# A change to a kernel

A Trainium2 kernel in raw Bass. Each change is traced through the code before it is run; then its result is given, and at the end why.

## The inputs

From the reference program:

~~~python
D_MODEL = 1024
BATCH = 1
SEQ = 256
DEPTH = 2
MLSTM_INNER = 2 * D_MODEL
MLSTM_HEADS = 4
MLSTM_HEAD_DIM = MLSTM_INNER // MLSTM_HEADS
MLSTM_CONV = 4
QKV_BLOCK = 4
MLSTM_CHUNK = 128
S5_GROUP = 16
S5_GROUPS = D_MODEL // S5_GROUP
S5_STATE = 64
S5_CHUNK = 128
DT_MIN = 0.001
DT_MAX = 0.1
D_FF = 2816
N_EXPERTS = 8
TOP_K = 2
N_EVEN = (DEPTH + 1) // 2
N_ODD = DEPTH // 2
DEEPNORM_ALPHA = (2 * DEPTH) ** 0.25
DEEPNORM_BETA = (8 * DEPTH) ** -0.25
LN_EPS = 1e-5
GRID_W = 64
CTX_LEN = 256
N_MIXERS = 3
EPS = 1e-6
ROPE_BASE = 10000.0
Q_BLOCK = 128
N_MOD = 6
MLA_HEADS = 8
MLA_NOPE = 128
MLA_ROPE = 64
MLA_V = 128
MLA_Q_RANK = 384
MLA_KV_RANK = 256
HG_HEADS = 8
HG_DK = D_MODEL // HG_HEADS
HG_DV = D_MODEL // HG_HEADS
HG_CHUNK = 64
DF_HEADS = 8
DF_DQK = D_MODEL // (2 * DF_HEADS)
DF_DV = 2 * DF_DQK
D_FF_2 = -(-(8 * D_MODEL) // (3 * 256)) * 256
N_MLA = (DEPTH + N_MIXERS - 1) // N_MIXERS
N_HG = (DEPTH + N_MIXERS - 2) // N_MIXERS
N_DF = DEPTH // N_MIXERS
def setup_inputs(seed=0):
    out = dict(first_inputs(seed))
    for name, value in second_inputs(seed + 1).items():
        if name != "x":
            out[name + "_2"] = value
    return out
def setup_inputs(seed=0):
    import zlib
    import numpy as np
    out = dict(_drawn_inputs(seed))
    spreads = {}
    factors = {'ada_b': 3.279,
     'ln_mix_g': 2.729,
     'ln_mix_b': 2.83,
     'ln_ffn_g': 2.924,
     'ln_ffn_b': 2.824,
     'mlstm_conv_b': 6.962,
     'mlstm_norm_w': 8.0,
     'mlstm_skip': 8.0,
     's5_lambda_re': 64.0,
     's5_lambda_im': 40.512,
     's5_b_re': 64.0,
     's5_b_im': 64.0,
     's5_c_re': 46.016,
     's5_c_im': 64.0,
     's5_log_dt': 55.424,
     's5_b_glu': 6.132,
     'norm1_w_2': 7.053,
     'norm2_w_2': 6.452,
     'mla_q_norm_w_2': 8.0,
     'mla_kv_norm_w_2': 8.0,
     'mla_qn_w_2': 8.0,
     'mla_qr_w_2': 8.0,
     'mla_kn_w_2': 8.0,
     'mla_kr_w_2': 8.0,
     'hg_o_norm_w_2': 27.082}
    for name, (base, spread) in spreads.items():
        noise = np.random.default_rng([zlib.crc32(name.encode()), seed]).standard_normal(out[name].shape)
        drawn = base * np.exp(spread * noise) if base else spread * noise
        out[name] = jnp.asarray(drawn.astype(out[name].dtype))
    for name, factor in factors.items():
        out[name] = (out[name] * factor).astype(out[name].dtype)
    return out
~~~

## The kernel

This version passes the check below. Parts that the changes do not touch are left out, as marked.

~~~python
from contextlib import ExitStack
import numpy as np
import concourse.bass as bass
from concourse import mybir
P = 128
F32 = mybir.dt.float32
ALU = mybir.AluOpType
ACT = mybir.ActivationFunctionType
AX = mybir.AxisListType
D = 1024
T = 256
DC = D // P
# ... lines 13 to 22 left out
FC = FF // P
FSTEPS = FC // 2
NE = 8
SLOTS = 96
QUADS = NE * FC // 4
# ... lines 28 to 33 stand in the diff
ATT_SCALE = (NOPE + ROPE) ** -0.5
RING = 6
SLOT = 2048
NB = 4
BANK = 512
LEVELS = [1, 2, 4, 8, 16, 32, 64]
ADA_STEPS = {"a": 4, "b": 20, "c": 24}
ADA_BATCH = {"a": 32, "b": 32, "c": 12}
# ... lines 42 to 47 stand in the diff
    def put(name, a):
        full = np.zeros((P, a.shape[1]), np.float32)
        full[: a.shape[0]] = a
# ... lines 51 to 59 left out
    put("before", np.tile((np.arange(NE)[None] < np.arange(NE)[:, None]).reshape(1, -1), (P, 1)))
    rows = T // 64
    row = np.repeat(np.arange(rows, dtype=np.float32), 64)
    col = np.tile(np.arange(64, dtype=np.float32), rows)
# ... lines 64 to 68 left out
    rot = np.zeros((ROPE, ROPE), np.float32)
# ... lines 70 to 77 left out
        same = p[:, None] // (2 * b) == p[None] // (2 * b)
# ... lines 79 to 82 left out
    where, at = {}, 0
# ... lines 84 to 87 left out
def reserve(counts):
    first, n = {}, 0
    for name, k in counts:
        first[name] = n
# ... lines 92 to 100 left out
def expert_tiles():
    order, late = [], None
    for q in range(QUADS + 1):
        if q < QUADS:
            order.append(("gate_up", q, 0))
            if late is not None:
                order.append(("down", late, 1))
                late = None
            order += [("gate_up", q, i) for i in range(1, 4)]
        if q:
            order.append(("down", q - 1, 0))
            if two_experts(q - 1):
                late = q - 1
# ... lines 114 to 139 left out
def attention_sequence(scores_first):
    seq = [("S", 0, k, 0) for k in range(3)]
    for j in range(AH // 2):
        for k in range(3):
# ... lines 144 to 148 left out
            seq += scores + turned if scores_first else turned + scores
            if k == 2:
# ... lines 151 to 164 stand in the diff
def build_program(nc, w, const, out):
    _, cols = shape_constants()
    tile_of, job_of = reserve(TILES), reserve(JOBS)
    with ExitStack() as ctx:
        signals = {}
        def S(name):
            if name not in signals:
                signals[name] = ctx.enter_context(nc.semaphore(name))
            return signals[name]
        def sb(name, shape, scope=ctx):
            return scope.enter_context(nc.sbuf_tensor(name, shape, F32))
        loaded = [S(f"slot_loaded{i}") for i in range(RING)]
        tile_begun = S("tile_begun")
        bank_full = [S(f"bank_full{i}") for i in range(NB)]
        bank_out = [S(f"bank_out{i}") for i in range(NB)]
        psum = ctx.enter_context(nc.psum_tensor("psum", [P, 8, BANK], F32))
        ring = sb("ring", [P, RING, SLOT])
        cst = sb("cst", [P, const.shape[1] - 2 * P])
        par = sb("par", [P, 5 * P])
        xT = sb("xT", [P, DC, T])
        mod = sb("mod", [P, 4, 48, 2])
        mod1 = sb("mod1", [P, 4, 48, 2])
# ... lines 187 to 191 left out
        one = sb("one", [P, 3])
# ... lines 193 to 195 left out
        def c_(name):
            a, b = cols[name]
            return cst[:, a:b]
# ... lines 199 to 210 left out
        def wait_free(pe, j, it=None, per=0):
            if it is not None or j // NB > 0:
                pe.wait_ge(bank_out[j % NB], val(j // NB, it, per // NB))
        def wait_full(eng, j, it=None, per=0):
            eng.wait_ge(bank_full[j % NB], val(j // NB + 1, it, per // NB))
        def full(ins, j):
            ins.then_inc(bank_full[j % NB], 1)
        def out_of(ins, j):
            ins.then_inc(bank_out[j % NB], 1)
        def wait_out(eng, j, it=None, per=0):
            eng.wait_ge(bank_out[j % NB], val(j // NB + 1, it, per // NB))
        def bank(j):
            return psum[:, j % NB, :]
# ... lines 224 to 243 left out
        def ada_rows(stage, b):
            return min(ADA_BATCH[stage], ADA_STEPS[stage] - b * ADA_BATCH[stage])
# ... lines 246 to 249 left out
        act_in = sb("act_in", [P, DC, T])
        first = ctx.enter_context(ExitStack())
        xm = sb("xm", [P, IC, T + 4], first)
        zs = sb("zs", [P, IC, T], first)
        work = ExitStack()
# ... lines 255 to 262 left out
        prow_at, prow_dmas, n_rows = {}, [], 0
        def rows_of(name, ap, width=P):
# ... lines 265 to 299 left out
        def col(name, k=0, n=1):
            a = prow_at[name] + k
            return par[:, a:a + n]
        order_ = sb("order", [P, 2, P], first)
        earlier, slots = order_[:, 0], order_[:, 1]
# ... lines 305 to 325 left out
        ffn_bufs = {"ffn0": (hid, sil)}
        work = ExitStack()
# ... lines 328 to 354 stand in the diff
        lg = sb("lg", [P, 8, 2, NE], work)
        cmp_ = sb("cmp_", [P, 2, 2, NE, NE], work)
# ... lines 357 to 365 left out
        u_tok = zs[:, 8:16].rearrange("p c t -> p (c t)").rearrange("p (a d) -> p a d", a=2)
# ... lines 367 to 379 left out
        ctxT = sb("ctxT", [P, DC, T], second)
        norm_gain = sb("norm_gain", [P, DC, 2], second)
        halves = (xT, ctxT)
        work = ExitStack()
# ... lines 384 to 389 left out
        kr = sb("kr", [P, 1, T2], work)
# ... lines 391 to 419 left out
        work = ExitStack()
# ... lines 421 to 431 left out
        N_GATE_UP = 2 * FSTEPS
# ... lines 433 to 457 left out
        work = ExitStack()
# ... lines 459 to 492 left out
        work = ExitStack()
# ... lines 494 to 534 left out
        def _(sp):
# ... lines 536 to 542 left out
            def load_cols(t, mat, n0, n, k0=0, kc=DC, it=None, per=0):
                src = mat[k0 * P:(k0 + kc) * P].rearrange("(c p) n -> p c n", p=P)[:, :, bass.ds(n0, n)]
                load(t, kc * n, [("p (c n) -> p c n", dict(c=kc))], src, it, per)
# ... lines 546 to 548 left out
            def ada(t0, mat, n0, tiles):
                def body(it, j):
                    s = step_of(it, j // 2, 3)
                    load_cols(t0 + j, mat, s * BANK + n0, BANK, k0=4 * (j % 2), kc=4, it=it, per=6)
                for j in range(6):
                    body(None, j)
                if tiles // 6 >= 2:
                    with sp.Fori(1, tiles // 6) as it:
                        for j in range(6):
                            body(it, j)
                for j in range(tiles - tiles % 6, tiles):
                    body(None, j)
            def ffn(t0, gate, up, down, steps=FSTEPS):
                def pair(t, s, it):
                    e = s // FSTEPS if steps > FSTEPS else 0
                    for i, mat in enumerate((gate, up)):
                        rows = mat[bass.ds(e * D, D)] if steps > FSTEPS else mat
                        load_cols(t + i, rows, (s % FSTEPS) * 256, 256, it=it, per=6)
# ... lines 567 to 579 left out
                ada(tile_of["ada_a"], w["ada_w"][0], 0, 8)
            def stage_mlstm():
                t0 = tile_of["m_in"]
# ... lines 583 to 590 left out
                ada(tile_of["ada_b"], w["ada_w"][0], 8 * 256, 16)
                ada(tile_of["ada_b"] + 16, w["ada_w"][1], 0, 24)
                t0 = tile_of["m_out"]
                for j in range(8):
                    load_cols(t0 + j, w["mlstm_w_out"][0], 256 * (j % 4), 256, k0=8 * (j // 4))
            def stage_ffn0():
                w13 = w["ffn_w13"][0]
                ffn(tile_of["ffn0"], w13[:, 0:FF], w13[:, FF:2 * FF], w["ffn_w2"][0])
# ... lines 599 to 610 stand in the diff
                    e, c = chunk_at(q, g0)
                    src = w13[e, 2 * i * P:2 * (i + 1) * P].rearrange("(k p) (u n) -> p k u n", p=P, u=2)
# ... lines 613 to 652 left out
            def by_quarters(t0, l):
# ... lines 654 to 658 left out
                for i in range(12):
                    k0 = 4 * (i % 6)
# ... lines 661 to 696 left out
        def _(pe):
            def mm_pair(t, j, src, kc=DC, start=True, stop_=True, it=None, per_t=0, per_j=0, width=256, before=None):
                wait_tile(pe, t, it, per_t)
                wait_free(pe, j, it, per_j)
                tile = ring[:, t % RING, :]
                for n in range(2):
                    for k in range(kc):
                        if before is not None and n == 0:
                            before(k)
                        last = pe.matmul(bank(j)[:, n * T:(n + 1) * T],
                                         tile[:, k * width + n * P:k * width + (n + 1) * P], src(k),
                                         start=start and k == 0, stop=stop_ and k == kc - 1)
                        if n == 0 and k == 0:
                            last.then_inc(tile_begun, 1)
                full(last, j)
# ... lines 712 to 716 left out
            def turn(j, srcs, rows=P):
                wait_free(pe, j)
                for i, src in enumerate(srcs):
                    n = src.shape[0]
                    m = src.free_size()
                    last = pe.transpose(bank(j)[0:m, i * P:i * P + n], src, ident[0:n, 0:n])
                full(last, j)
            def ada_step(stage, s, n):
                held, batch = (csil_one, csil_two)[n - 1], ADA_BATCH[stage]
                r = s % batch
                ends = r == batch - 1 or s == ADA_STEPS[stage] - 1
                if s == 0:
# ... lines 729 to 735 stand in the diff
                        wait_tile(pe, t + k // 4)
                    g = 32 * (k % 4)
                    last = pe.matmul(psum[g:g + width, 6, :], held[:, k, at:at + width],
# ... lines 739 to 744 left out
            def ada_columns(stage, b, n):
                rows = n * ada_rows(stage, b)
                pe.wait_ge(S("mod_rows_out"), ADA_COUNT[stage] + b)
                for m in range(4):
                    at = ADA_AT[stage] + 4 * n * ADA_BATCH[stage] * b + m * rows
                    last = pe.matmul(psum[:, 7, at:at + rows], mod_rows[:, m * P:(m + 1) * P], c_("pick")[:, 0:rows],
                                     start=True, stop=True)
                last.then_inc(S("mods_full"), 1)
# ... lines 753 to 767 left out
            def half_sums(j, src, t0, t1):
                for c in range(DC):
                    g = 32 * (c % 4)
                    last = pe.matmul(bank(j)[g:g + 32, t0:t1], ones[:, 0:32], src(c), start=c < 4, stop=c >= 4,
                                     skip_group_check=True)
# ... lines 773 to 849 left out
            def stage_mlstm():
                for j in range(16):
                    mm_pair(tile_of["m_in"] + j, in_job(j), lambda k: act_in[:, k],
                            before=(lambda k: pe.wait_ge(S("mlstm_in_ready"), k + 1)) if j == 0 else None)
# ... lines 854 to 946 left out
                        t, j = tile_of["m_out"] + 4 * half + g, job_of["m_out"] + g
# ... lines 948 to 962 left out
                layer_norm(0, lambda g: wait_out(pe, job_of["m_out"] + g))
            def stage_ffn0():
# ... lines 965 to 972 stand in the diff
                            turn(job_of["s_cT"] + g, [ctok[:, g // 2, 4 * (g % 2) + i].rearrange("p d s -> p (d s)")
                                                      for i in range(4)])
                ffn("ffn0", FSTEPS, lambda k: pe.wait_ge(S("ffn0_in_ready"), k + 1), turn_b_or_c)
# ... lines 976 to 1022 stand in the diff
                    for n in range(2):
                        for k in range(k0, k1):
# ... lines 1025 to 1033 left out
                read_out(DC - 1)
                for i in (1, 2):
# ... lines 1036 to 1043 stand in the diff
                wait_free(pe, j)
                for a in range(2):
# ... lines 1046 to 1065 left out
                for g in range(4):
                    wait_out(pe, job_of["u_tok"] + g)
# ... lines 1068 to 1640 left out
        def _(act):
# ... lines 1642 to 1654 left out
            def mod_rows_out(stage, b=0):
                act.wait_ge(S("ada_full"), ADA_COUNT[stage] + b)
                act.activation(mod_rows, psum[:, 6, :], ACT.Copy).then_inc(S("mod_rows_out"), 1)
# ... lines 1658 to 1673 left out
            def stage_prep():
# ... lines 1675 to 1677 left out
                act.activation(csil_one[:, :, 31:32], col("c", 0, DC)[:, :, None], ACT.Silu).then_inc(S("csil_ready"), 1)
# ... lines 1679 to 1684 left out
            def stage_mlstm():
# ... lines 1686 to 1693 left out
                for c in range(IC):
                    act.wait_ge(S("conv_sum_ready"), c + 1)
                    act.activation(xc[:, c], xc[:, c], ACT.Silu, bias=col("mlstm_conv_b", c)).then_inc(S("conv_ready"), 1)
# ... lines 1697 to 1708 left out
                act.activation(gate_rows[0:NH, 2], gate_rows[0:NH, 2], ACT.Ln, bias=one[0:NH, 0:1]).then_inc(S("ln_f_ready"), 1)
# ... lines 1710 to 1715 left out
                for h in range(NH):
                    for s in range(2):
                        act.wait_ge(S("decay_sum_ready"), 2 * h + s + 1)
                        act.activation(decay[:, s], decay[:, s], ACT.Exp, bias=cT[:, s, h:h + 1]).then_inc(S("decay_ready"), 1)
# ... lines 1720 to 1733 left out
            def s5_exponentials():
                act.wait_ge(S("s5_in"), 9 * 16)
                act.activation(sv[:, 0], sv[:, 0], ACT.Exp).then_inc(S("dt_ready"), 1)
# ... lines 1737 to 1741 left out
            def stage_ffn0():
                act.wait_ge(S("ffn0_in_ready"), 1)
                act.dma_start(router_w[:], w["moe_router"][0].rearrange("(c p) e -> p c e", p=P)).then_inc(S("s5_in"), 16)
                for i, name in enumerate(("s5_b_re", "s5_b_im")):
                    act.dma_start(bmat[:, i], w[name][0].rearrange("(j g) p h -> (g p) j h", g=2)).then_inc(S("s5_in"), 16)
# ... lines 1747 to 1751 left out
                for g in range(2):
                    act.dma_start(sv[g * SP_:(g + 1) * SP_, 0], log_dt[g:g + 1].broadcast_to([SP_, NPAIR]),
# ... lines 1754 to 1763 stand in the diff
                    j = job_of["s_cT"] + g
                    wait_full(act, j)
                    out_of(act.activation(cmT[:, g // 2, 4 * (g % 2):4 * (g % 2) + 4],
                                          bank(j).rearrange("p (c s) -> p c s", s=P), ACT.Copy), j)
# ... lines 1768 to 1787 stand in the diff
                    for n in range(2):
                        last = act.activation(sil[:, i % 2, n], bank(j)[:, n * T:(n + 1) * T], ACT.Sigmoid,
                                              bias=col("s5_b_glu", DC + 2 * i + n))
                    out_of(last, j)
                layer_norm(2)
            def stage_moe():
# ... lines 1794 to 1799 left out
                def few_tokens():
                    for g in range(16):
                        act.wait_ge(S("gathered"), g + 1)
                        act.activation(xe[:, g // 2, (g % 2) * 4 * SLOTS:(g % 2 + 1) * 4 * SLOTS],
                                       psum[:, g % 4, 0:4 * SLOTS], ACT.Copy).then_inc(S("gathered_out"), 1)
# ... lines 1805 to 1809 left out
                    def y_out(e):
# ... lines 1811 to 1853 left out
                wait_out(act, job_of["ctxT"] + 3)
                act.activation(rms_sq[:, :, T:T2], ctxT[:], ACT.Square).then_inc(S("ctx_sq_ready"), 1)
# ... lines 1856 to 1870 left out
            def stage_mla():
# ... lines 1872 to 1899 left out
                for kind, j, k, i in ATTN_ACT:
# ... lines 1901 to 1911 left out
                    elif kind == "T":
# ... lines 1913 to 1919 left out
                        act.activation(dst, src, ACT.Copy).then_inc(S("probT_out"), 1)
# ... lines 1921 to 2038 left out
        def _(dve):
# ... lines 2040 to 2053 left out
            def ada(stage, l, c0, s0, steps):
                dve.wait_ge(S("mods_full"), ADA_COUNT[stage])
                at, rows, c1 = ADA_AT[stage], ada_rows(stage, 0), c0 + 4 * steps
                bias = col(f"ada_b{l}", c0, c1 - c0).rearrange("p (s m) -> p s m", m=4)
                src = psum[:, 7, at:at + 4 * rows].rearrange("p (m s) -> p s m", m=4)[:, s0:s0 + steps]
                dst = mod[:, l, c0:c1, 0].rearrange("p (s m) -> p s m", m=4)
                dve.tensor_tensor(dst, src, bias, ALU.add)
                dve.drain()
                dve.tensor_scalar(mod1[:, l, c0:c1, 0], mod[:, l, c0:c1, 0], 1.0, None, ALU.add)
                dve.drain()
# ... lines 2064 to 2271 left out
            def s5_parameters():
                dt, th, lam, mag, kk, sn, hs, den, ar, ai, kr, ki, cs, t1 = (sv[:, i] for i in range(14))
                lr, li = col("lam_re", 0, NPAIR), col("lam_im", 0, NPAIR)
                def step(*a):
                    dve.tensor_tensor(*a)
                    dve.drain()
                def step_s(*a):
                    dve.tensor_scalar(*a)
                    dve.drain()
# ... lines 2281 to 2294 left out
                dve.tensor_scalar(hs, sn, 0.5, None, ALU.mult).then_inc(S("theta_ready"), 1)
# ... lines 2296 to 2307 left out
                step(kr, kr, t1, ALU.add)
                step(kr, kr, den, ALU.mult)
                step(ki, ai, lr, ALU.mult)
# ... lines 2311 to 2316 stand in the diff
                dve.drain()
                dve.tensor_copy(csil_two[:, :, 22:24], csil[:, :, 0:2]).then_inc(S("csil_two_ready"), 1)
                hidden_steps("ffn0", FSTEPS, s5_parameters)
                affine(0, "ffn", 1, 0)
                dve.wait_ge(S("rot_ready"), 1)
# ... lines 2322 to 2381 stand in the diff
                        last = dve.scalar_tensor_tensor(res[:, 2 * i + n], bank(j)[:, n * T:(n + 1) * T],
                                                        col("s5_b_glu", 2 * i + n), sil[:, i % 2, n], ALU.add, ALU.mult)
# ... lines 2384 to 2751 left out
            def stage_ffn3():
# ... lines 2753 to 2772 left out
                def gate_up_quads(n):
# ... lines 2774 to 2782 left out
                    dve.wait_ge(S("gate_silu_ready"), FSTEPS + 8 + i + 1)
# ... lines 2784 to 2818 left out
        def _(pool):
            def bc(v, n):
                return v[:, :, None].broadcast_to([P, v.shape[1], n])
            def step(*a):
                pool.tensor_tensor(*a)
                pool.drain()
# ... lines 2825 to 2837 left out
            for h in range(NH):
# ... lines 2839 to 2858 stand in the diff
                fr, fi = (a[:, :, n - 1:n].broadcast_to([P, a.shape[1], n]) for a in to[0:2])
                cos_to, sin_to = to[2], to[3]
                step(cos_to, er, fr, ALU.mult)
                step(tmp, ei, fi, ALU.mult)
                step(cos_to, cos_to, tmp, ALU.subtract)
                step(sin_to, er, fi, ALU.mult)
# ... lines 2865 to 2899 stand in the diff
                    st = nstat[:, m % 2]
# ... lines 2901 to 3005 left out
    table, _ = shape_constants()
# ... lines 3007 to 3012 left out
~~~

## The check

Each version is built for the chip and then run in the instruction-level simulator with its race detector on. The run must end, and the outputs must be finite and agree with the reference within bounds. A version can fail by a data race, a semaphore race, a deadlock, NaN or inf, wrong values, a read of memory that it has not written, or a refusal by the build. The simulator fills memory that was never written with NaN and refuses most reads of bytes that still belong to an earlier tile. The race detector takes semaphore waits and drains, with what follows from them, as order. Queue order serves between TensorE's matmuls and transposes, except in the row-tile case below; on another engine it does not order a compute instruction's write after an earlier compute instruction's read, whatever the distance. It also counts as data races, when nothing orders them, two engines on one PSUM bank and 32-partition quadrant, reads included; two matmuls from different row tiles of one tiling mode into one bank and quadrant; and two Pool instructions in which different Q7 cores both read or both write the same 16 partitions, the cores being counted from each operand's start partition. A wait on an engine's compute instruction covers its earlier compute instructions. Most reads of SBUF or PSUM bytes last written under another tensor's name are refused, padding included.

## Change 1, to the kernel above

~~~diff
--- before.py
+++ after.py
@@ -28,6 +28,8 @@
 SG, SP_, SH = 64, 64, 16
 SL = T
 NPAIR = SG // 2
+SB = SL // 2
+NUNIT = NPAIR // 2
 AH = 8
 NOPE, ROPE = 128, 64
 QR, KVR = 384, 256
@@ -42,6 +44,7 @@
 ADA_COUNT = {"a": 1, "b": 2, "c": 3}
 ADA_AT = {"a": 0, "b": 16, "c": 0}
 EARLY_Z = 2
+GLU_ADA = {3: (18, 19), 4: (20,), 5: (21,), 6: (22, 23)}
 def shape_constants():
     p = np.arange(P)
     parts = {}
@@ -151,14 +154,15 @@
                 seq.append(("O", j, 0, 0))
     return seq + [("O", AH // 2 - 1, 0, 1)]
 ATTN_PE, ATTN_ACT = attention_sequence(True), attention_sequence(False)
-TILES = [("ada_a", 8), ("m_in", 16), ("ada_b", 40), ("m_out", 8), ("ffn0", 3 * FSTEPS), ("ada_c", 48), ("glu", 8),
+TILES = [("ada_a", 8), ("m_in", 16), ("ada_b", 40), ("m_out", 8), ("ffn0", 3 * FSTEPS), ("ada_c", 36), ("glu", 3), ("ada_c18", 4), ("glu3", 1),
+         ("ada_c20", 2), ("glu4", 1), ("ada_c21", 2), ("glu5", 1), ("ada_c22", 4), ("glu6", 2),
          ("moe", 3 * FSTEPS * NE), ("mla_in", 3), ("mla_uq", 4), ("mla_ukv", 2), ("mla_o", 4),
          ("ffn2", 34), ("hg_z", 8), ("hg_q", 4), ("hg_i", 4), ("hg_g", 4), ("hg_o", 4),
          ("ffn3", 34)]
 JOBS = [("params", 1), ("xT", 4), ("late_params", 4), ("m_in", 8 + EARLY_Z), ("m_fold", 4), ("m_z", 8 - EARLY_Z), ("m_qk", 16), ("m_fsel", 1),
         ("m_v", 8), ("m_cT", 1), ("m_rows", NH), ("m_head", 4 * NH),
-        ("m_out", 4), ("ln0", 4), ("ffn0", 2 * FSTEPS - 2), ("s_bT", 4), ("ffn0_last", 2), ("s_cT", 4), ("ln1", 4),
-        ("s_pair", NPAIR), ("glu", 8), ("ln2", 4), ("router", 1), ("u_tok", 4), ("places", 1), ("ctxT", 4), ("ln3", 4), ("rms0", 3),
+        ("m_out", 4), ("ln0", 4), ("ffn0", 2 * FSTEPS - 2), ("s_bT", 8), ("ffn0_last", 2), ("s_cT", 4), ("ln1", 4),
+        ("s_unit", NUNIT), ("glu", 8), ("ln2", 4), ("router", 1), ("u_tok", 4), ("places", 1), ("ctxT", 4), ("ln3", 4), ("rms0", 3),
         ("mla_seq", len(MLA_SEQ) - AH // 2), ("mla_o", 8), ("rms1", 3),
         ("rms2", 3), ("hg_q", 4), ("hg_i", 8), ("hg_g0", 1),
         ("hg_g1", 1), ("hg_wk", 8), ("hg_g2", 1), ("hg_state", 4), ("hg_g3", 1), ("hg_sums", 1), ("hg_spread", 4), ("hg_o", 4), ("rms3", 3)]
@@ -328,27 +332,37 @@
         bT = sb("bT", [P, 2, DC, P], work)
         ctok = sb("ctok", [P, 2, DC, 2, SP_], work)
         cmT = sb("cmT", [P, 2, DC, P], work)
-        rot = sb("rot", [P, 2, 2, NPAIR, SL // 2], work)
+        rot = sb("rot", [P, 2, NPAIR, SB], work)
         sv = sb("sv", [P, 14, NPAIR], work)
         csil_two = sb("csil_two", [P, DC, 46], work)
+        abT = sb("abT", [P, 2, DC, P], work)
+        caT = sb("caT", [P, 2, DC, P], work)
+        abpad = sb("abpad", [P, 2, DC, P], work)
+        bmat = sb("bmat", [P, 2, NPAIR, SH], work)
+        direct = sb("direct", [P, DC, 2 * SH], work)
         work.close()
-        late = rot[:, 1].rearrange("p k j t -> p (k j t)")
-        bmat = late[:, 0:2 * NPAIR * SH].rearrange("p (i j h) -> p i j h", i=2, h=SH)
-        bbar = late[:, 2 * NPAIR * SH:4 * NPAIR * SH].rearrange("p (i j h) -> p i j h", i=2, h=SH)
         gT = zs[:, 8:16]
         bpad = gT.rearrange("p c t -> p (c t)").rearrange("p (i c s) -> p i c s", i=2, c=DC)
         xrows = xm.rearrange("p c t -> p (c t)")[:, 0:IC * T].rearrange("p (c t) -> p c t", t=T)
         dbl = xrows[:, 0:8].rearrange("p a t -> p (a t)").rearrange("p (j n) -> p j n", n=64)
-        dbl_wide = xrows[:, 0:8].rearrange("p a t -> p (a t)").rearrange("p (j n) -> p j n", n=SL // 2)
         btmp = xrows[:, 8:10].rearrange("p a t -> p (a t)").rearrange("p (j n) -> p j n", n=SH)
-        zris, ztmp = (xrows[:, 0:2], xrows[:, 2:4]), xrows[:, 10:12]
+        bbar = xrows[:, 12:16].rearrange("p a t -> p (a t)").rearrange("p (i j h) -> p i j h", i=2, h=SH)
+        zris, ztmp = (xrows[:, 0:2], xrows[:, 2:4], xrows[:, 8:10]), xrows[:, 10:12]
         xparts = (xrows[:, 4:8], xrows[:, 12:16], zs[:, 0:4], zs[:, 4:8])
-        ctok_flat = ctok.rearrange("p a b c d -> p (a b c d)")
-        c_re_neg = ctok_flat[:, 0:DC * P].rearrange("p (c s) -> p c s", s=P)
-        def turn(k, p):
-            return rot[:, :, k, bass.ds(p, 1), :].rearrange("p h o t -> p o h t").broadcast_to([P, 2, 2, SL // 2])
-        def halves_of(a):
-            return a.rearrange("p k (h t) -> p k h t", h=2)
+        ca_tmp = ctok.rearrange("p a b c d -> p (a b c d)")[:, 0:DC * P].rearrange("p (j h) -> p j h", h=2 * SH)
+        def turn(k, b):
+            return rot[:, k, None, 2 * b:2 * b + 2, :].broadcast_to([P, 2, 2, SB])
+        def of_pairs(a):
+            return a.rearrange("p k (n t) -> p k n t", n=2)
+        def steps_of(a):
+            return a.rearrange("p (t e) -> p e t", e=2)
+        def ada_tile(stage, s):
+            if stage == "c" and s >= 18:
+                first = max(n for n in (18, 20, 21, 22) if n <= s)
+                return tile_of[f"ada_c{first}"] + 2 * (s - first)
+            return tile_of[f"ada_{stage}"] + 2 * s
+        def glu_tile(j):
+            return tile_of["glu"] + j if j < 3 else tile_of[f"glu{j}"] if j < 7 else tile_of["glu6"] + 1
         work = ExitStack()
         gate_bc = sb("gate_bc", [P, NE, T], work)
         gate8 = sb("gate8", [P, T], work)
@@ -599,12 +613,21 @@
             def stage_s5():
                 sp.dma_start(order_[:], const[:, cst.shape[1]:].rearrange("p (i s) -> p i s", i=2)
                              ).then_inc(S("order_in"), 16)
-                for l in range(2):
-                    ada(tile_of["ada_c"] + 24 * l, w["ada_w_2"][l], 0, 24)
-                t0, glu = tile_of["glu"], w["s5_w_glu"][0]
-                for j in range(4):
-                    load_cols(t0 + 2 * j, glu, 256 * j, 256)
-                    load_cols(t0 + 2 * j + 1, glu, D + 256 * j, 256)
+                def ada_c(s):
+                    l, at = divmod(s, ADA_BATCH["c"])
+                    for half in range(2):
+                        load_cols(ada_tile("c", s) + half, w["ada_w_2"][l], at * BANK, BANK, k0=4 * half, kc=4)
+                def glu(j):
+                    load_cols(glu_tile(j), w["s5_w_glu"][0], 256 * (j // 2) + D * (j % 2), 256)
+                for s in range(18):
+                    ada_c(s)
+                for j in range(3):
+                    glu(j)
+                for j, steps in GLU_ADA.items():
+                    for s in steps:
+                        ada_c(s)
+                    glu(j)
+                glu(7)
             def stage_moe():
                 w13, down = w["moe_w13"][0], w["moe_w2"][0]
                 def gate_up_part(t, dst, q, i, g0, n):
@@ -729,7 +752,7 @@
                     pe.wait_ge(S("csil_ready" if n == 1 else "csil_two_ready"), 1)
                 elif r == 0:
                     ada_columns(stage, s // batch - 1, n)
-                t, width = tile_of[f"ada_{stage}"] + 2 * s, n * batch
+                t, width = ada_tile(stage, s), n * batch
                 at = width - n * (r + 1)
                 for k in range(DC):
                     if k % 4 == 0:
@@ -965,8 +988,9 @@
                 def turn_b_or_c(which):
                     if which == 0:
                         pe.wait_ge(S("bpad_ready"), 1)
-                        for g in range(4):
-                            turn(job_of["s_bT"] + g, [bpad[:, g // 2, 4 * (g % 2) + i] for i in range(4)])
+                        for g in range(8):
+                            pad = (bpad, abpad)[g // 4]
+                            turn(job_of["s_bT"] + g, [pad[:, g // 2 % 2, 4 * (g % 2) + i] for i in range(4)])
                     else:
                         pe.wait_ge(S("s5_in"), 9 * 16)
                         for g in range(4):
@@ -976,47 +1000,58 @@
                 layer_norm(1, lambda g: pe.wait_ge(S("ln_sum_ready"), g + 1), lambda: ada_step("c", 0, 2))
                 ada_step("c", 1, 2)
             def stage_s5():
-                wait_out(pe, job_of["s_bT"] + 3)
-                def drive_two(b):
-                    c = b // 2
-                    for p in (2 * b, 2 * b + 1):
-                        wait_free(pe, job_of["s_pair"] + p)
+                wait_out(pe, job_of["s_bT"] + 7)
+                def drive(b):
+                    c, j = b // 2, job_of["s_unit"] + b
+                    wait_free(pe, j)
                     if b % 2 == 0:
                         pe.wait_ge(S("s5_u_ready"), c + 1)
                     for i in range(2):
-                        for p in (2 * b, 2 * b + 1):
-                            r, j = 32 * (p % 4), job_of["s_pair"] + p
-                            last = pe.matmul(bank(j)[:, i * T:(i + 1) * T], bT[r:r + 32, i, c], act_in[r:r + 32, c],
-                                             start=True, stop=True)
-                            if i:
-                                full(last, j)
+                        for e, held in enumerate((abT, bT)):
+                            for n in range(2):
+                                r = 32 * (2 * (b % 2) + n)
+                                last = pe.matmul(bank(j)[:, i * T + n * SB:i * T + (n + 1) * SB], held[r:r + 32, i, c],
+                                                 steps_of(act_in[r:r + 32, c])[:, e], start=e == 0, stop=e == 1,
+                                                 skip_group_check=True)
+                    full(last, j)
+                def direct_products():
+                    pe.wait_ge(S("cmT_ready"), 1)
+                    for c in range(DC):
+                        for i in range(2):
+                            last = pe.matmul(psum[:, NB + c // 4, (c % 4) * P:(c % 4 + 1) * P], bpad[:, i, c], cmT[:, i, c],
+                                             start=i == 0, stop=i == 1)
+                    last.then_inc(S("s5_y_full"), 1)
                 def read_out(c):
-                    pe.wait_ge(S("s5_x_ready"), 4 * c + 4)
+                    pe.wait_ge(S("s5_x_ready"), 2 * c + 2)
+                    pe.wait_ge(S("s5_y_out"), max(c, 1))
                     if c == 0:
-                        pe.wait_ge(S("cmT_ready"), 1)
-                    if c >= 2:
-                        pe.wait_ge(S("s5_y_out"), c - 1)
-                    terms = ((cmT[:, 0], 0), (c_re_neg, 2), (cmT[:, 1], 1), (cmT[:, 1], 3))
-                    for n, (held, part) in enumerate(terms):
-                        for i in range(4):
-                            r = 32 * i
-                            last = pe.matmul(psum[r:r + 32, NB + c % 2, 0:T], held[:, c, r:r + 32], xparts[i][:, part],
-                                             start=n == 0, stop=n == 3)
+                        pe.wait_ge(S("cmT_ready"), 2)
+                    groups = [(32 * i, xparts[(2 * c + i // 2) % 4], i % 2) for i in range(4)]
+                    out = [psum[r:r + 32, NB + c % 2, 0:T] for r, _, _ in groups]
+                    for (r, _, _), y in zip(groups, out):
+                        pe.matmul(y[:, 0:SB], direct[r:r + 32, c], steps_of(act_in[r:r + 32, c])[:, 0], start=True, stop=False,
+                                  skip_group_check=True)
+                    for i in range(2):
+                        for (r, x, n), y in zip(groups, out):
+                            pe.matmul(y[:, SB:T], cmT[:, i, c, r:r + 32], x[:, i, n * SB:(n + 1) * SB], start=i == 0, stop=i == 1,
+                                      skip_group_check=True)
+                    for i in range(2):
+                        for (r, x, n), y in zip(groups, out):
+                            last = pe.matmul(y[:, 1:SB], caT[:, i, c, r:r + 32], x[:, i, n * SB:(n + 1) * SB - 1], start=False,
+                                             stop=i == 1, skip_group_check=True)
                     last.then_inc(S("s5_y_full"), 1)
-                drive_two(0)
-                drive_two(1)
-                for c in range(DC):
-                    if c + 1 < DC:
-                        drive_two(2 * c + 2)
-                    ada_step("c", 3 * c + 2, 2)
-                    if c + 1 < DC:
-                        drive_two(2 * c + 3)
-                        ada_step("c", 3 * c + 3, 2)
-                        read_out(c)
-                        ada_step("c", 3 * c + 4, 2)
-                ada_columns("c", 1, 2)
+                drive(0)
+                direct_products()
+                drive(1)
+                drive(2)
+                for b in range(NUNIT):
+                    if b + 3 < NUNIT:
+                        drive(b + 3)
+                    ada_step("c", b + 2, 2)
+                    if b % 2 and b + 1 < NUNIT:
+                        read_out(b // 2)
                 def glu_part(i, k0, k1):
-                    t, j = tile_of["glu"] + i, job_of["glu"] + i
+                    t, j = glu_tile(i), job_of["glu"] + i
                     wait_tile(pe, t)
                     if k0 == 0:
                         wait_free(pe, j)
@@ -1036,8 +1071,12 @@
                     glu_part(i, 0, DC - 1)
                 for i in range(3):
                     glu_part(i, DC - 1, DC)
-                for j in range(3, 8):
-                    mm_pair(tile_of["glu"] + j, job_of["glu"] + j, lambda k: gT[:, k])
+                for j, steps in GLU_ADA.items():
+                    for n in steps:
+                        ada_step("c", n, 2)
+                    mm_pair(glu_tile(j), job_of["glu"] + j, lambda k: gT[:, k])
+                ada_columns("c", 1, 2)
+                mm_pair(glu_tile(7), job_of["glu"] + 7, lambda k: gT[:, k])
                 layer_norm(2, lambda g: pe.wait_ge(S("ln_sum_ready"), 4 + g + 1))
             def stage_moe():
                 j = job_of["router"]
@@ -1754,10 +1793,10 @@
                                  allow_slow_non_contiguous=True
                                  ).then_inc(S("s5_in"), 16)
                 def b_out():
-                    for g in range(4):
+                    for g in range(8):
                         j = job_of["s_bT"] + g
                         wait_full(act, j)
-                        out_of(act.activation(bT[:, g // 2, 4 * (g % 2):4 * (g % 2) + 4],
+                        out_of(act.activation((bT, abT)[g // 4][:, g // 2 % 2, 4 * (g % 2):4 * (g % 2) + 4],
                                               bank(j).rearrange("p (c s) -> p c s", s=P), ACT.Copy), j)
                 silu_steps("ffn0", FSTEPS, s5_exponentials, b_out)
                 for g in range(4):
@@ -1768,20 +1807,26 @@
                 layer_norm(1)
             def stage_s5():
                 def gelu(c):
-                    act.wait_ge(S("s5_y_out"), c + 1)
+                    act.wait_ge(S("s5_y_out"), c + 2)
                     act.activation(gT[:, c], gT[:, c], ACT.Gelu_apprx_tanh).then_inc(S("gelu_ready"), 1)
                 for c in range(DC):
                     act.wait_ge(S("s5_u_ready"), c + 1)
                     act.activation(xT[:, c], res[:, c], ACT.Identity, bias=ln_affine[:, 3, c:c + 1],
                                    scale=ln_affine[:, 2, c:c + 1]).then_inc(S("x_kept"), 1)
+                act.wait_ge(S("s5_y_full"), 1)
+                for r in range(0, P, 32):
+                    last = act.activation(direct[r:r + 32].rearrange("p (b c) h -> p b c h", b=2),
+                                          psum[r:r + 32, NB:NB + 2].rearrange("p b (c s) -> p b c s", s=P)[:, :, :, r:r + 32],
+                                          ACT.Copy)
+                last.then_inc(S("s5_y_out"), 1)
                 for c in range(DC):
-                    if c == 2:
+                    if c == 4:
                         mod_rows_out("c", 0)
-                    if c == DC - 2:
-                        mod_rows_out("c", 1)
                     gelu(c)
                 for i in range(4):
                     j = job_of["glu"] + 2 * i + 1
+                    if i == 3:
+                        mod_rows_out("c", 1)
                     wait_full(act, j)
                     if i >= 2:
                         wait_out(act, job_of["glu"] + 2 * (i - 2))
@@ -2311,6 +2356,19 @@
                 step(t1, ar, li, ALU.mult)
                 step(ki, ki, t1, ALU.subtract)
                 step(ki, ki, den, ALU.mult)
+                kr2, ki2, cs2, sn2, ar0 = kk, den, hs, th, lam
+                step(ar0, mag, cs, ALU.mult)
+                step(kr2, kr, ar0, ALU.mult)
+                step(t1, ki, ai, ALU.mult)
+                step(kr2, kr2, t1, ALU.subtract)
+                step(ki2, kr, ai, ALU.mult)
+                step(t1, ki, ar0, ALU.mult)
+                step(ki2, ki2, t1, ALU.add)
+                step(cs2, sn, sn, ALU.mult)
+                step_s(cs2, cs2, -2.0, 1.0, ALU.mult, ALU.add)
+                step(sn2, sn, cs, ALU.mult)
+                step_s(sn2, sn2, 2.0, None, ALU.mult)
+                step(mag, mag, mag, ALU.mult)
                 dve.nop().then_inc(S("s5_params_ready"), 1)
             def stage_ffn0():
                 dve.memset(csil_two[:], 0.0)
@@ -2322,60 +2380,59 @@
                 ffn_residual(0, "ffn0")
                 layer_norm(1, 0, "ffn", "s5_u_ready")
             def stage_s5():
-                def pair(c, i):
-                    p = 4 * c + i
-                    j = job_of["s_pair"] + i
-                    dve.drain()
-                    dve.wait_ge(bank_full[j % NB], c + (j // NB + 1))
-                    b = halves_of(bank(j).rearrange("p (k t) -> p k t", k=2))
-                    zri = zris[i % 2]
-                    z, zt = halves_of(zri), halves_of(ztmp)
-                    sin = turn(1, p)
-                    if isinstance(c, int) and i < 2:
-                        dve.wait_ge(S("x_kept"), 2 * i + 2)
-                    else:
-                        dve.wait_ge(S("s5_x_ready"), p - 1)
-                    dve.tensor_tensor(zt[:, 0], b[:, 1], sin[:, 0], ALU.mult)
-                    dve.scalar_tensor_tensor(zt[:, 1], b[:, 0], -1.0, sin[:, 0], ALU.mult, ALU.mult)
-                    out_of(dve.tensor_tensor(z, b, turn(0, p), ALU.mult), j)
+                def unit(b):
+                    j = job_of["s_unit"] + b
+                    dve.drain()
+                    wait_full(dve, j)
+                    v = of_pairs(bank(j).rearrange("p (k t) -> p k t", k=2))
+                    zri = zris[b % 3]
+                    z, zt = of_pairs(zri), of_pairs(ztmp)
+                    sin = turn(1, b)
+                    if b < 2:
+                        dve.wait_ge(S("x_kept"), 2 * b + 2)
+                    elif b > 2:
+                        dve.wait_ge(S("s5_x_ready"), b - 2)
+                    dve.tensor_tensor(zt[:, 0], v[:, 1], sin[:, 0], ALU.mult)
+                    dve.scalar_tensor_tensor(zt[:, 1], v[:, 0], -1.0, sin[:, 0], ALU.mult, ALU.mult)
+                    out_of(dve.tensor_tensor(z, v, turn(0, b), ALU.mult), j)
                     dve.drain()
                     dve.tensor_tensor(zri, zri, ztmp, ALU.add)
                     dve.drain()
-                    mag_t = sv[:, 3, bass.ds(p, 1)].broadcast_to([P, SL])
-                    for k in range(2):
-                        last = dve.tensor_tensor_scan(zri[:, k], mag_t, zri[:, k], 0.0, ALU.mult, ALU.add)
+                    for n in range(2):
+                        mag_t = sv[:, 3, 2 * b + n:2 * b + n + 1].broadcast_to([P, SB])
+                        for k in range(2):
+                            last = dve.tensor_tensor_scan(z[:, k, n], mag_t, z[:, k, n], 0.0, ALU.mult, ALU.add)
                     last.then_inc(S("s5_z_ready"), 1)
-                def y_out(c, back):
-                    c = c + back
-                    dve.wait_ge(S("s5_y_full"), c + 1)
-                    dve.scalar_tensor_tensor(gT[:, bass.ds(c, 1), :], act_in[:, bass.ds(c, 1), :],
-                                             par[:, bass.ds(prow_at["s5_d"] + c, 1)],
-                                             psum[:, bass.ds(NB + c % 2, 1), 0:T], ALU.mult, ALU.add
+                def y_out(c):
+                    dve.wait_ge(S("s5_y_full"), c + 2)
+                    dve.scalar_tensor_tensor(gT[:, c].rearrange("p (t e) -> p t e", e=2),
+                                             act_in[:, c].rearrange("p (t e) -> p t e", e=2), col("s5_d", c),
+                                             psum[:, NB + c % 2, 0:T].rearrange("p (e t) -> p t e", e=2), ALU.mult, ALU.add
                                              ).then_inc(S("s5_y_out"), 1)
-                for i in range(4):
-                    pair(0, i)
-                with dve.Fori(1, DC) as c:
-                    for i in range(4):
-                        pair(c, i)
-                        if i == 2:
-                            y_out(c, -1)
-                y_out(DC, -1)
-                dve.wait_ge(S("mods_full"), 4)
-                both = mod[:, 2:4].rearrange("p l (s m) n -> p (l s) m n", m=4)
-                for b in range(2):
-                    s0, n = b * ADA_BATCH["c"], ada_rows("c", b)
-                    at = 4 * 2 * s0
-                    dve.tensor_copy(both[:, s0:s0 + n], psum[:, 7, at:at + 8 * n].rearrange("p (m s n) -> p s m n", m=4, n=2))
-                dve.drain()
-                for l in (2, 3):
-                    bias = col(f"ada_b{l}", 0, 48)[:, :, None].broadcast_to([P, 48, 2])
-                    dve.tensor_tensor(mod[:, l], mod[:, l], bias, ALU.add)
-                dve.drain()
-                dve.tensor_scalar(mod1[:, 2:4], mod[:, 2:4], 1.0, None, ALU.add)
-                dve.drain()
+                def later_mods():
+                    dve.wait_ge(S("mods_full"), 4)
+                    both = mod[:, 2:4].rearrange("p l (s m) n -> p (l s) m n", m=4)
+                    for b in range(2):
+                        s0, n = b * ADA_BATCH["c"], ada_rows("c", b)
+                        at = 4 * 2 * s0
+                        dve.tensor_copy(both[:, s0:s0 + n], psum[:, 7, at:at + 8 * n].rearrange("p (m s n) -> p s m n", m=4, n=2))
+                    dve.drain()
+                    for l in (2, 3):
+                        bias = col(f"ada_b{l}", 0, 48)[:, :, None].broadcast_to([P, 48, 2])
+                        dve.tensor_tensor(mod[:, l], mod[:, l], bias, ALU.add)
+                    dve.drain()
+                    dve.tensor_scalar(mod1[:, 2:4], mod[:, 2:4], 1.0, None, ALU.add)
+                    dve.drain()
+                for b in range(NUNIT):
+                    unit(b)
+                    if b % 2 and b > 1:
+                        y_out(b // 2 - 1)
+                y_out(DC - 1)
                 affine(1, "mix", 1, 24)
                 for i in range(4):
                     j = job_of["glu"] + 2 * i
+                    if i == 3:
+                        later_mods()
                     wait_out(dve, j + 1)
                     wait_full(dve, j)
                     for n in range(2):
@@ -2839,20 +2896,22 @@
                 hc = slice(h * HC, (h + 1) * HC)
                 pool.wait_ge(S("h_scaled"), h + 1)
                 pool.tensor_tensor(hT[:, hc], hT[:, hc], xc[:, hc], ALU.add).then_inc(S("h_out_ready"), 1)
-            sn, kr, ki, cs = (sv[:, i] for i in (5, 10, 11, 12))
+            kr, ki, kr2, ki2, cs2, sn2, ar0, ai = (sv[:, i] for i in (10, 11, 4, 7, 6, 1, 2, 9))
             pool.wait_ge(S("s5_params_ready"), 1)
             pool.wait_ge(S("s5_in"), 9 * 16)
-            for i in range(2):
-                step(bbar[:, i], bmat[:, i], bc(kr, SH), ALU.mult)
-                step(btmp, bmat[:, 1 - i], bc(ki, SH), ALU.mult)
-                step(bbar[:, i], bbar[:, i], btmp, ALU.add if i else ALU.subtract)
-                last = pool.tensor_tensor(
-                    bpad[:, i].rearrange("p c s -> p (c s)").rearrange("p (j g h) -> p j g h", g=2, h=SH),
-                    bbar[:, i, :, None, :].broadcast_to([P, NPAIR, 2, SH]),
-                    c_("half")[:, None, :, None].broadcast_to([P, NPAIR, 2, SH]), ALU.mult)
-            last.then_inc(S("bpad_ready"), 1)
-            pool.tensor_copy(rot[:, 0, 0, :, 0], cs)
-            pool.tensor_copy(rot[:, 0, 1, :, 0], sn)
+            for pad, (re, im) in ((bpad, (kr, ki)), (abpad, (kr2, ki2))):
+                for i in range(2):
+                    step(bbar[:, i], bmat[:, i], bc(re, SH), ALU.mult)
+                    step(btmp, bmat[:, 1 - i], bc(im, SH), ALU.mult)
+                    step(bbar[:, i], bbar[:, i], btmp, ALU.add if i else ALU.subtract)
+                    last = pool.tensor_tensor(
+                        pad[:, i].rearrange("p c s -> p (c s)").rearrange("p (j g h) -> p j g h", g=2, h=SH),
+                        bbar[:, i, :, None, :].broadcast_to([P, NPAIR, 2, SH]),
+                        c_("half")[:, None, :, None].broadcast_to([P, NPAIR, 2, SH]), ALU.mult)
+                pool.drain()
+            pool.nop().then_inc(S("bpad_ready"), 1)
+            pool.tensor_copy(rot[:, 0, :, 0], cs2)
+            pool.tensor_copy(rot[:, 1, :, 0], sn2)
             pool.drain()
             def double(to, n, tmp):
                 er, ei = to[0][:, :, 0:n], to[1][:, :, 0:n]
@@ -2865,35 +2924,39 @@
                 step(tmp, ei, fr, ALU.mult)
                 step(sin_to, sin_to, tmp, ALU.add)
             n = 1
-            while n < SL // 2:
-                double((rot[:, 0, 0], rot[:, 0, 1], rot[:, 0, 0, :, n:2 * n], rot[:, 0, 1, :, n:2 * n]), n, dbl[:, :, 0:n])
+            while n < SB:
+                double((rot[:, 0], rot[:, 1], rot[:, 0, :, n:2 * n], rot[:, 1, :, n:2 * n]), n, dbl[:, :, 0:n])
                 n *= 2
-            for half in range(2):
-                pairs = slice(half * NPAIR // 2, (half + 1) * NPAIR // 2)
-                double((rot[:, 0, 0, pairs], rot[:, 0, 1, pairs], rot[:, 1, 0, pairs], rot[:, 1, 1, pairs]), n, dbl_wide)
             pool.nop().then_inc(S("rot_ready"), 1)
             wait_out(pool, job_of["s_cT"] + 3)
             parity = c_("parity")[:, None, :].broadcast_to([P, DC, P])
             for i in range(2):
                 pool.tensor_tensor(cmT[:, i], cmT[:, i], parity, ALU.mult)
             pool.drain()
-            pool.tensor_scalar(cmT[:, 1], cmT[:, 1], -1.0, None, ALU.mult)
-            pool.tensor_scalar(c_re_neg, cmT[:, 0], -1.0, None, ALU.mult).then_inc(S("cmT_ready"), 1)
-            def turn_back(c, i):
-                p = 4 * c + i
-                z, x, xt = (halves_of(a) for a in (zris[i % 2], xparts[i][:, 0:2], xparts[i][:, 2:4]))
-                pool.wait_ge(S("s5_z_ready"), p + 1)
-                if isinstance(c, int) and i == 0:
+            pool.tensor_scalar(cmT[:, 1], cmT[:, 1], -1.0, None, ALU.mult).then_inc(S("cmT_ready"), 1)
+            pool.drain()
+            held_re, held_im = (cmT[:, i].rearrange("p c s -> p (c s)").rearrange("p (j h) -> p j h", h=2 * SH) for i in range(2))
+            ca_re, ca_im = (caT[:, i].rearrange("p c s -> p (c s)").rearrange("p (j h) -> p j h", h=2 * SH) for i in range(2))
+            step(ca_re, held_re, bc(ar0, 2 * SH), ALU.mult)
+            step(ca_tmp, held_im, bc(ai, 2 * SH), ALU.mult)
+            step(ca_re, ca_re, ca_tmp, ALU.add)
+            step(ca_im, held_im, bc(ar0, 2 * SH), ALU.mult)
+            step(ca_tmp, held_re, bc(ai, 2 * SH), ALU.mult)
+            pool.tensor_tensor(ca_im, ca_im, ca_tmp, ALU.subtract).then_inc(S("cmT_ready"), 1)
+            def turn_back(b):
+                z, x = of_pairs(zris[b % 3]), xparts[b % 4]
+                kept, crossed = of_pairs(x[:, 0:2]), of_pairs(x[:, 2:4])
+                pool.wait_ge(S("s5_z_ready"), b + 1)
+                if b == 0:
                     pool.wait_ge(S("x_kept"), DC)
-                if not isinstance(c, int) and i == 0:
-                    pool.wait_ge(S("s5_y_full"), c)
-                pool.tensor_tensor(xt, z[:, ::-1], turn(1, p), ALU.mult)
-                pool.tensor_tensor(x, z, turn(0, p), ALU.mult).then_inc(S("s5_x_ready"), 1)
-            for i in range(4):
-                turn_back(0, i)
-            with pool.Fori(1, DC) as c:
-                for i in range(4):
-                    turn_back(c, i)
+                if b >= 4:
+                    pool.wait_ge(S("s5_y_full"), b // 2)
+                pool.tensor_tensor(crossed, z[:, ::-1], turn(1, b), ALU.mult)
+                step(kept, z, turn(0, b), ALU.mult)
+                pool.tensor_tensor(x[:, 0], x[:, 0], x[:, 2], ALU.subtract)
+                pool.tensor_tensor(x[:, 1], x[:, 1], x[:, 3], ALU.add).then_inc(S("s5_x_ready"), 1)
+            for b in range(NUNIT):
+                turn_back(b)
             for kind, m, c in MLA_SEQ:
                 if kind == "S":
                     name, h, n, rows, dst, weight, slots = item_of(m)
~~~

### Trace

1. Hunks in order.
- Constants: SB=128, NUNIT=16, GLU_ADA added. TILES splits ada_c (36+4+2+2+4 = 48) and glu (3+1+1+1+2 = 8). JOBS: s_bT 8, s_unit 16.
- Buffers: rot becomes [P,2,32,128]; abT, caT, abpad, bmat and direct are allocated; bbar, ca_tmp and a third zris entry are views.
- SP stage_s5: new load order through `ada_tile` and `glu_tile`.
- PE: eight s_bT turns; `drive`, `direct_products`, `read_out`; ada steps placed among the glu tiles.
- ACT: eight b_out copies, the `direct` copy, shifted waits on s5_y_out and mod_rows_out.
- DVE: squared parameters, `unit`, `y_out`, `later_mods`.
- Pool: abpad, the rotation table, caT, `turn_back`.

2. Space. rot goes from 2*2*32*128*4 = 65536 bytes to 32768. Added: abT 8192, caT 8192, abpad 8192, bmat 4096, direct 1024, in all 29696. The total falls by 3072 bytes in this scope, so no overflow comes from here.

3. Tile order. SP loads ada steps 0 to 17, glu 0 to 2, steps 18 and 19, glu 3, step 20, glu 4, step 21, glu 5, steps 22 and 23, glu 6, glu 7. PE consumes steps 0 and 1 in ffn0, `ada_step("c", b + 2, 2)` for b=0..15 gives steps 2 to 17, then glu 0 to 2 and the GLU_ADA loop. The sequences agree. `ada_tile` for s=23 gives ada_c22 + 2; `glu_tile(7)` is glu6 + 1. This closes.

4. Could ada_columns deadlock? Step 12 falls at b=10 and waits for mod_rows_out, which ACT issues after gelu(3). That needs s5_y_out 5, which is y_out(3), issued by DVE after unit(9). drive(9) ran at b=6 and read_out(3) at b=7, both earlier on PE. At the end ACT runs `mod_rows_out("c", 1)` at i == 3, after step 23 has been issued, before glu 7 is needed. DVE's later_mods waits mods_full 4 at the same place. No cycle appears.

5. s5_y_out now has two writers: ACT's direct copy (value 1) and DVE's y_out. Can they swap? y_out(0) waits `s5_y_full` 2, which needs read_out(0), which waits `max(c,1)` = 1. So ACT's increment precedes. read_out(2) waits 2, so y_out(0) has left bank 4. This closes.

6. zris has three entries. unit(2) writes xrows 8:10, which held btmp; Pool finished btmp before rot_ready, and DVE waits for that. unit(3) waits s5_x_ready 1, so turn_back(0) has read entry 0. xparts has four entries: turn_back(4) waits s5_y_full 2, that is, direct plus read_out(0), the readers of units 0 and 1. This is enough for slot 0 and, at b=5, for slot 1. b=6 waits 3, which is read_out(1). This closes.

7. `drive(b)` on PE. Question: do the new matmuls into one bank come from different row tiles?
`r = 32 * (2 * (b % 2) + n)` and `bank(j)[:, i * T + n * SB:i * T + (n + 1) * SB], held[r:r + 32, i, c]`.
For b=0: n=0 has r=0 and n=1 has r=32. Both contract 32 rows, so the operands' start partitions put them in row tiles 0 and 32. The output is all 128 partitions of `bank(j)`, and j depends on b only.
So the first two matmuls are: row tile 0 into bank j columns 0:128, all four quadrants; row tile 32 into the same bank, columns 128:256, all four quadrants. They have the same 32x128 tile shape, thus one tiling mode.
The removed code gave each pair p its own j, hence p and p+1 different banks; within one bank both i used the same r.

8. Is anything between them that orders them? The only waits are `wait_free` and s5_u_ready before the loop; `full(last, j)` after its last matmul is an increment. There is no wait or drain between n=0 and n=1. The Trainium skill's PSUM page says that different row tiles may not access one bank at the same time, that software must synchronise them, and that two such writes into one bank and quadrant raise the collision. TensorE queue order does not serve across row tiles under the check. The pair recurs for every i, e and b: at b=7, r=64 and 96; at b=15 the same. This is a data race on every run.

9. The same lines have a second fault. For i=0 the order is e=0,n=0 `start=True`; e=0,n=1 `start=True`; e=1,n=0 `start=False`. The skill's PSUM page says that `first_mm` clears the written bits of the whole 2 KiB bank on the quadrants written. The n=1 start clears the bits of columns 0:128, so the following e=1,n=0 overwrites there and the abT term is lost. For i=0,n=1 the bits survive until i=1, so that sum is right. The values of the first pair of each unit would be wrong.

10. `read_out`. The direct matmuls contract rows r to r+32 and write quadrant r only, so different row tiles meet in no quadrant; that part closes. The later cmT and caT matmuls contract 128 rows, a different mode. The written bits again fail: `y[:, SB:T]` with `start=i == 0` clears quadrant r's bits in the bank, then caT into `y[:, 1:SB]` with `start=False` first overwrites, and the direct term is lost in columns 1:128.

11. `direct_products`: 128-row operands, each column block's two matmuls are adjacent, start then accumulate, so the clearing by later blocks harms nothing. ACT reads banks 4 and 5 after s5_y_full 1. Closes.

12. Pool's caT reads ar0 (slot 2) and ai (slot 9), written before s5_params_ready. The cmT_ready count of 2 is awaited by read_out(0), while direct_products needs 1. Closes.

13. Ranking. Steps 7 and 8 give a certain race at the first drive, before any output is compared. Steps 9 and 10 give wrong values that only the final comparison would show. The forecast is a data race in PSUM between the row tiles of `drive(0)`; wrong values are the alternative should the race not be reported.

Verdict before the run: it fails with a data race (chance of passing: 4 in 100).

### Result

The version failed with a data race.

~~~text
PsumBankConflict: PSUM bank conflict (core 0): PE WRITE(psum) and the earlier PE WRITE(psum) both use PSUM bank 1, partitions 0-31, and nothing orders them: the earlier instruction is PE instruction #1451 and engine PE is only synchronized with PE instructions through #1442. PSUM collision: two Tensor Engine matmuls from different row tiles (stationary operands at SBUF partitions 0 and 32, tiling mode 32x128) write the same PSUM bank quadrant (partitions 0-127 and 0-127) without ordering. The PE array runs different row tiles of one tiling mode concurrently; on trn2 this is NRT error 1004 (PSUM_COLLISION) at 4 or more fp32 columns per matmul and silently wrong sums at 1-2 columns.
Prior Instruction I-3210 :  PE Matmult wait:S[s5_u_ready]>=1 out=[dt.float32@psum_set+512:[[4096, 128], [1, 128]]] in=[dt.float32@act_in_set:[[2048, 32], [2, 128]], dt.float32@abT_set:[[2048, 32], [1, 128]]] start_tensor_calc=True stop_tensor_calc=False tile_size=(32, 128) tile_position=(0, 0) 
Current Instruction I-3211 :  PE Matmult out=[dt.float32@psum_set+640:[[4096, 128], [1, 128]]] in=[dt.float32@act_in_set+65536:[[2048, 32], [2, 128]], dt.float32@abT_set+65536:[[2048, 32], [1, 128]]] start_tensor_calc=True stop_tensor_calc=False tile_size=(32, 128) tile_position=(32, 0) 
~~~

## Trying a fix

Steps 7 and 8 found it: I-3210 and I-3211 are `drive(0)`'s `abT` matmuls at rows 0 and 32, both into bank 1. This repair orders the row tiles by a completion. Steps 9 and 10 hold too; both matmul orders are mended.

~~~diff
--- before.py
+++ after.py
@@ -1007,8 +1007,11 @@
                     if b % 2 == 0:
                         pe.wait_ge(S("s5_u_ready"), c + 1)
-                    for i in range(2):
-                        for e, held in enumerate((abT, bT)):
-                            for n in range(2):
-                                r = 32 * (2 * (b % 2) + n)
+                    for n in range(2):
+                        r = 32 * (2 * (b % 2) + n)
+                        if n == 1:
+                            last.then_inc(S("csil_two_ready"), 1)
+                            pe.wait_ge(S("csil_two_ready"), b + 2)
+                        for i in range(2):
+                            for e, held in enumerate((abT, bT)):
                                 last = pe.matmul(bank(j)[:, i * T + n * SB:i * T + (n + 1) * SB], held[r:r + 32, i, c],
                                                  steps_of(act_in[r:r + 32, c])[:, e], start=e == 0, stop=e == 1,
@@ -1029,11 +1032,11 @@
                     groups = [(32 * i, xparts[(2 * c + i // 2) % 4], i % 2) for i in range(4)]
                     out = [psum[r:r + 32, NB + c % 2, 0:T] for r, _, _ in groups]
-                    for (r, _, _), y in zip(groups, out):
-                        pe.matmul(y[:, 0:SB], direct[r:r + 32, c], steps_of(act_in[r:r + 32, c])[:, 0], start=True, stop=False,
-                                  skip_group_check=True)
                     for i in range(2):
                         for (r, x, n), y in zip(groups, out):
                             pe.matmul(y[:, SB:T], cmT[:, i, c, r:r + 32], x[:, i, n * SB:(n + 1) * SB], start=i == 0, stop=i == 1,
                                       skip_group_check=True)
+                    for (r, _, _), y in zip(groups, out):
+                        pe.matmul(y[:, 0:SB], direct[r:r + 32, c], steps_of(act_in[r:r + 32, c])[:, 0], start=True, stop=False,
+                                  skip_group_check=True)
                     for i in range(2):
                         for (r, x, n), y in zip(groups, out):
~~~

`csil_two_ready` already stands at 1, awaited by PE at step 0, so `b + 2` counts each unit's first row tile, and no semaphore is added. Each start is followed at once by its accumulation, and in `read_out` the `cmT` sums are complete before the direct start clears their bits. A left-out wait on that semaphore, or left-out users of banks 4 and 5 or of the moved buffers, may still fail; passing is likelier. Chance of passing: 73 in 100.

The patched version passed the check.

The run confirms that the patched version ends with no race reported and with outputs within bounds; it was not run on a chip. The patch cures the fault: the wait on `csil_two_ready` holds the second row tile of each `drive(b)` until the first has completed. It gives up the overlap of a unit's two row tiles, once in each of 16 units. The reorderings in `drive` and `read_out` were not tested alone. That no left-out line waits on `csil_two_ready` in a harmful way was a guess.

## Why change 1 failed

The deciding rule comes from the Trainium skill's PSUM page and from the message alike: row tiles of one tiling mode run concurrently, and queue order does not separate them within a bank and quadrant. Before the change each pair p had a bank of its own, hence one r per bank, and `wait_free` guarded its reuse. A chip would be harmed: the page measures error 1004 at 4 or more fp32 columns, and here there are 128. This version was not run on one.

The trace in hindsight. The forecast was right. Steps 7 and 8 decided it.

Step 11 closes the use of banks 4 and 5 for `direct_products` without the left-out lines that show their earlier users. The failing run does not test that, but the patched version leaves that use as it was and passes.

The second fault of steps 9 and 10 follows from the whole-bank clearing rule, but no run showed it alone. The patched version has neither form: in `drive` each start is followed by its own accumulation, and in `read_out` the cmT sums are complete before the direct matmul clears the quadrant's bits. The deadlock question of step 4 stays untested in the failing version; the patched version, with the same order of ada steps and glu tiles, runs to its end.

To carry over. When matmuls whose operands cover fewer than 128 rows are regrouped to share a PSUM bank, list each one's operand start partition and output bank: different row tiles of one tiling mode need different banks or quadrants, or a wait on the first one's completion or an explicit drain between them. Then check that no `start=True` in that bank and quadrant falls inside another open accumulation.
